# A change to a kernel

A Trainium2 kernel in raw Bass. Each change is traced through the code before it is run; then its result is given, and at the end why.

## The inputs

From the reference program:

~~~python
D_MODEL = 1024
BATCH = 1
SEQ = 512
DEPTH = 2
DEC_BATCH = 8
DEC_SEQ = 8
PAST_LEN = 256
PAGE_SIZE = 128
N_A = DEPTH // 2
N_B = DEPTH - N_A
CONV_W = 31
N_HEADS = 16
N_KV = 4
GROUP = N_HEADS // N_KV
HEAD_DIM = D_MODEL // N_HEADS
KV_W = N_KV * HEAD_DIM
Q_W = N_HEADS * HEAD_DIM
L_CMP = 32
STRIDE = 16
CMP_R = L_CMP // STRIDE
CMP_HID = 2 * HEAD_DIM
L_SEL = 64
TOP_N = 16
WINDOW = 512
Q_BLK = 128
D_FF = (8 * D_MODEL + 3 * 256 - 1) // (3 * 256) * 256
N_MOD = 6 * DEPTH + 4
EPS = 1e-6
FORCE = 1e3
NEG = -1e30
kernel_name = 'yoco_conformer_nsa_decoder_step'
~~~

The reference program's inputs, by name, type and shape:

~~~text
x_prompt: float32 [1, 512, 1024]
x_sample: float32 [8, 8, 1024]
cache_kv: float32 [20, 128, 4, 4, 64]
page_table: int32 [8, 2]
state_win: float32 [8, 256, 2, 4, 64]
state_conv: float32 [1, 8, 30, 1024]
c_prompt: float32 [1, 1024]
c_sample: float32 [8, 1024]
w_ada: float32 [1024, 16384]
b_ada: float32 [16384]
norm_g: float32 [2, 2, 1024]
conv_w_pw1: float32 [1, 1024, 2048]
conv_b_pw1: float32 [1, 2048]
conv_w_dw: float32 [1, 31, 1024]
conv_b_dw: float32 [1, 1024]
conv_ln_g: float32 [1, 1024]
conv_ln_b: float32 [1, 1024]
conv_w_pw2: float32 [1, 1024, 1024]
ffn_w_up: float32 [2, 1024, 5632]
ffn_w_down: float32 [2, 2816, 1024]
kv_norm_g: float32 [1024]
w_kv: float32 [1024, 1536]
w_cmp1: float32 [2, 32, 64, 128]
w_cmp2: float32 [2, 128, 64]
pe_cmp: float32 [2, 32, 64]
nsa_w_in: float32 [1, 1024, 1072]
nsa_w_o: float32 [1, 1024, 1024]
final_norm_g: float32 [1024]
~~~

## The kernel

This version passes the check below. Parts that the changes do not touch are left out, as marked.

~~~python
from contextlib import ExitStack
import concourse.bass as bass
from concourse import mybir
F32 = mybir.dt.float32
F32R = mybir.dt.float32r
I32 = mybir.dt.int32
ACT = mybir.ActivationFunctionType
ALU = mybir.AluOpType
AX = mybir.AxisListType
P = 128
D = 1024
DC = D // P
TP = 512
NB, NT = 8, 8
TS = NB * NT
T = TP + TS
# ... lines 17 to 30 left out
NKS = PAST + TS
# ... lines 32 to 34 left out
NORMS = [(R_NG, 0, 1), (R_NG + 8, 3, 4), (R_KVG, 12, 13), (R_NG + 16, 6, 7), (R_NG + 24, 9, 10), (R_FING, 14, 15)]
# ... lines 36 to 45 left out
def _ffn_units(layer):
    out = []
    for hf in range(2):
        for p in range(FHC):
            out += [(f"up{layer}", 0, DC, hf * FH + p * P, P), (f"up{layer}", 0, DC, FF + hf * FH + p * P, P)]
        out += [(f"down{layer}", hf * FH, FHC, m * P, P) for m in range(DC)]
# ... lines 52 to 64 left out
STEPS = (CW + 3) // 4
# ... lines 66 to 69 left out
STRIP = 512
N_STRIP = 16 * D // STRIP
STRIPS_FIRST = 4
# ... lines 73 to 79 left out
assert STRIPS_FIRST + STRIPS_AHEAD + sum(STRIP_PLAN) + STRIPS_TAIL + STRIPS_LN + STRIPS_PW2 == N_STRIP
RING_ADA = 3
# ... lines 82 to 146 left out
def build(nc, a, o, c):
    ctx = ExitStack()
    with ctx:
        sems = {}
        def S(name):
            if name not in sems:
                sems[name] = ctx.enter_context(nc.semaphore(name))
            return sems[name]
        base = [(nc.sbuf_base + 31) // 32 * 32]
        def at(name, shape, off, dt=F32):
            return nc.alloc_sbuf_tensor_at(name, shape, dt, offset=off)
        def place(name, shape, dt=F32):
            n = 4
            for s in shape[1:]:
                n *= s
            off = base[0]
            base[0] += (n + 31) // 32 * 32
            return at(name, shape, off, dt)
# ... lines 165 to 168 left out
        x = place("x", [P, DC, T])
# ... lines 170 to 206 left out
        mods = place("mods", [P, 16 * DC, 1 + NB])
        rA = region(RING_ADA * 4 * STRIP * 4)
        ada = at("ada", [P, RING_ADA, 4, STRIP], rA)
# ... lines 210 to 221 left out
        nmin = at("nmin", [P, 2, 12], o3 + 896)
        sums = at("sums", [P, 2, 12], o3 + 1024)
        wgt = at("wgt", [P, 2, 12], o3 + 1152)
        assert o3 + 1312 <= rA + RING_ADA * 4 * STRIP * 4
        CPk = at("CPk", [P, 8, 4, NKV, P // 8], rF + 12 * T * 4)
        CPv = at("CPv", [P, 8, 4, NKV, P // 8], rF + 12 * T * 4 + 8192)
        expd = at("expd", [3 * NH, 3, P], rH + 34816)
        Pp = at("Pp", [P, 2, 8, TP], rH)
        Pc = at("Pc", [P, 2, G, NCP], rH + 32768)
        Pcs = at("Pcs", [P, 2, 16], rH + 33792)
        So = at("So", [P, HD], rH + 33920)
        rT = region(2 * T * 4)
        t2 = at("t2", [P, 2, T], rT)
        Cs = [at(f"Cs{i}", [P, 2, 512], off_) for i, off_ in enumerate((rW + 10240, rW + 18432, rR + 10752))]
        Cw = [at(f"Cw{i}", [P, 2, 512], off_) for i, off_ in enumerate((rW + 14336, rW + 22528, rT))]
        rR2 = region(T * 4)
        r = at("r", [P, T], rR2)
        oTs = at("oTs", [P, DC, TS], rR2)
# ... lines 240 to 248 stand in the diff
        stage = at("stage", [P, 2, D], rG)
        P2 = at("P2", [P, 8, 2 * NKV, TP // 16], rG)
        vc_s = at("vc_s", [NCS, NB, NKV, HD], rG)
        taps4 = at("taps4", [P, 2, 4, STEPS, 32], rG)
        ident = place("ident", [P, P])
        ones = place("ones", [P, P])
        vT = place("vT", [P, R_END])
        wdT = place("wdT", [P, CW * DC])
        rB = region(P * 4)
# ... lines 258 to 264 stand in the diff
        acoef = place("acoef", [P, DC, 1 + NB])
        epst = place("epst", [P, 1])
        scrap = place("scrap", [P, 1])
        distc = place("distc", [P, 4, NCP])
        maskc = place("maskc", [P, NCP])
        tmask = place("tmask", [P, NT])
        tabc = place("tabc", [P, NCS])
        rtmp = place("rtmp", [P, 2, TS])
        pgt = place("pgt", [1, NB * NPG], I32)
        qsc = place("qsc", [P, DC])
        slk = place("slk", [P, NH])
        nminS = place("nminS", [P, 2, 3])
        sumsS = place("sumsS", [P, 2, 3])
        wgtS = place("wgtS", [P, 2, 3])
        assert base[0] <= nc.sbuf_usable_end, (base[0], nc.sbuf_usable_end)
        ps = ctx.enter_context(nc.psum_tensor("ps", [P, 8, 512], F32))
        def tile(u, w=P):
            s = 2 * (u % RING)
            return ps[0:w, s:s + 2, 0:HT]
        def halves(ap):
            return ap.rearrange("p (b t) -> p b t", b=2)
        def half(t_, h):
            return t_[:, h * HT:(h + 1) * HT]
        def statsh(h):
            return ps[:, 6 + h, 0:HT]
# ... lines 290 to 296 stand in the diff
        raw_in = [S(f"raw_in{i}") for i in range(RING)]
        hi_ready, lo_ready = S("hi_ready"), S("lo_ready")
        tile_done, tile_free = S("tile_done"), S("tile_free")
        ada_in = [S(f"ada_in{i}") for i in range(3)]
        ada_used, ada_row, ada_tr, ada_ev = S("ada_used"), S("ada_row"), S("ada_tr"), S("ada_ev")
        x_upd = S("x_upd")
        W = {"pw1": a["conv_w_pw1"][0], "pw2": a["conv_w_pw2"][0], "kv": a["w_kv"],
             "in": a["nsa_w_in"][0], "wo": a["nsa_w_o"][0],
             "up0": a["ffn_w_up"][0], "up1": a["ffn_w_up"][1],
             "down0": a["ffn_w_down"][0], "down1": a["ffn_w_down"][1]}
        wada = a["w_ada"].rearrange("(c p) n -> p c n", p=P)
        def load_unit(sp, u, shift=0):
            name, r0, K, c0, w = UNITS[u]
            slot = u % RING
            src = W[name][r0:r0 + K * P, :].rearrange("(c p) n -> p c n", p=P)
            sp.dma_start(raw[:, slot, 0:K, 0:w], src[:, :, bass.ds(c0 + shift, w)]).then_inc(raw_in[slot], 16)
        def load_ada(sp, n):
            if n >= RING_ADA:
                sp.wait_ge(ada_used, n - RING_ADA + 1)
            c0, k0 = ORDER[n // 2] * STRIP, n % 2 * 4
            sp.dma_start(ada[:, n % RING_ADA], wada[:, k0:k0 + 4, c0:c0 + STRIP]).then_inc(ada_in[n % RING_ADA], 16)
        SPLIT_AHEAD = 3
        xi_rows = [P, P, P, P, TS, 120, 120]
# ... lines 320 to 324 left out
        page_rows = a["cache_kv"].rearrange("n (q e) t h d -> n q e (t h d)", e=2)
        win_rows = a["state_win"].rearrange("b (q e) t h d -> b q e (t h d)", e=2)
        kvp = o["kv_prompt"].rearrange("n s t h d -> n s (t h d)")
        kvs = o["kv_sample"].rearrange("b s t h d -> (b s) (t h d)")
        wps = o["win_prompt"].rearrange("b (n s) t h d -> (b n) s (t h d)", s=P)
        wss = o["win_sample"].rearrange("b s t h d -> b s (t h d)")
        CMP_PLAN = {0: [], 1: [], 2: [("bias", 0), ("turn", 0), ("turn", 1)], 3: [("turn", 2), ("turn", 3)],
                    4: [("hidden", 0)], 5: [("keys", 0)], 6: [("turn", 4), ("turn", 5)], 7: [("turn", 6), ("turn", 7)],
                    8: [("hidden", 1)], 9: [("keys", 1)], 10: [("pairs", 0)], 11: [("prompt", 0), ("prompt_out", 0)]}
        RT_PLAN = {0: [], 1: [0], 2: [1, 2], 3: [3, 4], 4: [5, 6], 5: [7, 8], 6: [9, 10, 11], 7: [12, 13, 14]}
        def turned(eng, m):
            j = TURN[m]
            eng.wait_ge(S("pt_act") if j % 2 else S("pt_dve"), j // 2 + 1)
        def smp_done(eng):
            for par in range(2):
                mine = [b for b in range(NB) if TURN[("s_oturn", b, 0)] % 2 == par]
                if mine:
                    turned(eng, ("s_oturn", mine[-1], 0))
        block = ctx.enter_context(nc.Block())
# ... lines 344 to 350 stand in the diff
                while n_ada < min(n, 2 * N_STRIP):
                    load_ada(sp, n_ada)
                    n_ada += 1
            u_next = 0
            def unit():
                nonlocal u_next
                if u_next >= RING:
                    sp.wait_ge(lo_ready, u_next - RING + 1)
                load_unit(sp, u_next)
                u_next += 1
            strips(4)
            unit()
            unit()
            strips(8)
            unit()
            strips(9)
            unit()
            strips(11)
# ... lines 369 to 371 left out
            strips(2 * (STRIPS_FIRST + STRIPS_AHEAD) + RING_ADA)
# ... lines 373 to 378 left out
            def plain(to):
                nonlocal u_next
                while u_next < to:
                    sp.wait_ge(lo_ready, u_next - RING + 1)
                    load_unit(sp, u_next)
                    u_next += 1
            for layer in range(2):
                if layer:
                    plain(U_WO)
                    for b in range(NB):
                        if b < 2:
                            sp.wait_ge(tile_done, U_WO)
                        elif b == 2:
                            sp.wait_ge(S("gs_dve"), 2)
                            sp.wait_ge(S("pt_pe"), TURN[("p_gates", 0, 0)] + 1)
                        else:
                            sp.wait_ge(S("s_pv"), b - 2)
                        for pg in range(NPG):
                            page = sp.value_load(pgt[0:1, b * NPG + pg:b * NPG + pg + 1], min_val=0,
                                                 max_val=a["cache_kv"].shape[0] - 1)
                            n = PG // 2
                            sp.dma_start(Cs[b % 3][pg * n:(pg + 1) * n],
                                         page_rows[bass.ds(page, 1), :, :, 512:1024].rearrange("n q e f -> (n q) e f"))\
                                .then_inc(S(f"s_in{b % 3}"), 16)
                        sp.dma_start(Cw[b % 3][:], win_rows[b]).then_inc(S(f"s_in{b % 3}"), 16)
                    sp.wait_ge(S("s_pv"), NB)
                    plain(U_WO + RING)
                for hf in range(2):
                    u0 = U_FFN[layer] + hf * F_UNITS
                    plain(u0)
                    n = 2 * LOOP_PAIRS
                    with sp.Fori(0, LOOPS) as i:
                        for k in range(n):
                            sp.wait_ge(lo_ready, i * n + (u0 + k - RING + 1))
                            load_unit(sp, u0 + k, shift=i * (LOOP_PAIRS * P))
# ... lines 414 to 417 left out
        def _(pool):
# ... lines 419 to 434 left out
            nc.gpsimd.memset(cpad[:], 0.0).then_inc(S("const"), 1)
# ... lines 436 to 440 left out
            pool.wait_ge(ada_used, 2 * STRIPS_FIRST - 1)
# ... lines 442 to 446 left out
            for j in range(DC):
                if j >= 2:
                    pool.wait_ge(S("cs_pe"), j - 1)
                nc.gpsimd.tensor_tensor(taps4[:, j % 2], sel32[:].unsqueeze(1).unsqueeze(1).to_broadcast([P, 4, STEPS, 32]),
# ... lines 451 to 456 left out
            pool.wait_ge(ada_ev, 16 * DC)
# ... lines 458 to 498 left out
            for tb in range(5):
# ... lines 500 to 504 left out
                else:
                    pool.dma_start(kvs, stage[0:TS, 0, :]).then_inc(S("kv_out0"), 16)
# ... lines 507 to 528 left out
            for tb in range(5):
                n = P if tb < 4 else TS
# ... lines 531 to 535 left out
            pool.wait_ge(S("y_out0"), 48)
            pool.wait_ge(S("y_out1"), 32)
            pool.wait_ge(S("thru"), 16 * (1 + NB))
        @block.scalar
        def _(act):
            A = nc.scalar.activation
            def split_hi(u, ub=None):
                if u >= NU:
                    return
                K, w = UNITS[u][2], UNITS[u][4]
                if ub is None:
                    act.wait_ge(raw_in[u % RING], 16 * (u // RING + 1))
                    if u >= RING:
                        act.wait_ge(tile_done, u - RING + 1)
                else:
                    i, n = ub
                    act.wait_ge(raw_in[u % RING], i * (16 * n // RING) + 16 * (u // RING + 1))
                    act.wait_ge(tile_done, i * n + (u - RING + 1))
                A(wh[:, u % RING, 0:K, 0:w], raw[:, u % RING, 0:K, 0:w], ACT.Copy).then_inc(hi_ready, 1)
# ... lines 555 to 568 stand in the diff
                A(halves(r[:]), stats0, ACT.Sqrt, scale=1.0 / D, bias=epst[:]).then_inc(S("st_rms"), 1)
            def square(g, m):
                act.wait_ge(x_upd, DC * HALF_RES[g] + m + 1)
                if m >= 2:
                    act.wait_ge(S("st_add"), 5 * g + max(m - 2, 1))
                A(t2[:, m % 2, :], x[:, m, :], ACT.Square).then_inc(S("st_sq"), 1)
            def square_half(g, m, h):
                if h == 0:
                    act.wait_ge(S("x_half"), 2 * g + m - DC + 3)
                    act.wait_ge(S("st_add"), 5 * g + m - 2)
                else:
                    act.wait_ge(x_upd, DC * HALF_RES[g] + m + 1)
                A(half(t2[:, m % 2], h), half(x[:, m], h), ACT.Square).then_inc(S("st_sqh"), 1)
            def root_half(g, h):
                act.wait_ge(S("st_ck"), 2 * g + h + 1)
                A(half(r, h), statsh(h), ACT.Sqrt, scale=1.0 / D, bias=epst[:]).then_inc(S("st_rms"), 1)
            def hi_half(g, h, cc):
                k = HALF_NORM[g]
                n = HT if h == 0 else TP - HT
                act.wait_ge(S("n_t"), 2 * DC * g + DC * h + cc + 1)
                dst = Hh if k < 5 else xf
                A(dst[:, cc, h * HT:h * HT + n], t2[:, cc % 2, h * HT:h * HT + n], ACT.Identity,
                  bias=mods[:, NORMS[k][1] * DC + cc, 0:1]).then_inc(S("n_hi"), 1)
            def end_stage(g):
# ... lines 593 to 610 left out
                if g == 3:
                    for tb in range(2):
                        act.wait_ge(S("f_pe"), tb + 1)
                        A(stage[:, tb].rearrange("p (b f) -> p b f", b=2), ps[:, 2 * tb:2 * tb + 2, :], ACT.Copy).then_inc(S("fe_act"), 1)
                else:
                    act.wait_ge(S("n_s"), 3 * g + 3)
                    A(Hh[:, :, TP:T], fs[:], ACT.Copy).then_inc(S("n_hi"), 1)
                for cc in range(DC):
                    hi_half(g, 1, cc)
            def norm3_hi():
                act.wait_ge(tile_done, U_IN)
                act.wait_ge(S("n3_s"), 3)
                A(Hh[:, :, TP:T], fs[:], ACT.Copy).then_inc(S("n3_hi"), 1)
                for cc in range(DC):
                    act.wait_ge(S("n3_t"), cc + 1)
                    A(Hh[:, cc, 0:TP], t2[:, cc % 2, 0:TP], ACT.Identity,
                      bias=mods[:, NORMS[3][1] * DC + cc, 0:1]).then_inc(S("n3_hi"), 1)
# ... lines 628 to 643 left out
            A(cpad[:, :, 0:1 + NB], ps[:, 6, 0:72].rearrange("p (b k) -> p k b", k=DC), ACT.Copy).then_inc(S("vec_act"), 1)
            def block_out(bk, at_=1):
# ... lines 646 to 653 left out
                A(dst, src, ACT.Copy).then_inc(S("xi_act"), 1)
# ... lines 655 to 659 left out
            act.wait_ge(S("xi_dve"), 5)
            act.wait_ge(S("xi_act"), 5)
# ... lines 662 to 673 left out
            def norm0_smp(q):
                act.wait_ge(S("n0_s"), 3 * q + 3)
                A(Hh[:, 4 * q:4 * q + 4, TP:T], fs[:, 4 * q:4 * q + 4], ACT.Copy).then_inc(S("n0_hi"), 1)
            def norm0_hi(cc):
                act.wait_ge(S("n0_t"), cc + 1)
                A(Hh[:, cc, 0:TP], t2[:, cc % 2, 0:TP], ACT.Identity, bias=mods[:, cc, 0:1]).then_inc(S("n0_hi"), 1)
# ... lines 680 to 685 left out
            norm0_hi(3)
            split_hi(2)
            norm0_smp(1)
            for cc in range(4, DC):
                norm0_hi(cc)
            for h in range(2):
                block_out(5, h)
            def sample_rows(j):
                if j == 0:
                    act.wait_ge(S("wd4"), 2)
                    act.wait_ge(S("xi_act"), 9)
                act.wait_ge(tile_free, 2 * (j + 1))
                if j:
                    act.wait_ge(S("cs_pe"), j)
                for g in range(4):
                    for sh in range(4):
                        n = (CW - 1 + NT - sh) * NB
                        A(us4[32 * sh:32 * sh + 32, g, 0:n], u_s[32 * g:32 * g + 32, j, sh:, :].rearrange("p t b -> p (t b)"),
# ... lines 704 to 710 stand in the diff
                for k in range(2):
                    u = 2 * j + k
                    if STRIP_PLAN[u] > 1:
                        strip_out(s_, s_ - 1)
                        s_ += 1
                    if k == 1:
                        act.wait_ge(tile_done, u + 1)
                        if j >= 2:
                            act.wait_ge(tile_free, 2 * (j - 1))
                        else:
                            act.wait_ge(S("n0_lo"), 10)
                        A(halves(t2[:, j % 2, :]), tile(u), ACT.Sigmoid,
                          bias=vT[:, R_B1 + DC + j:R_B1 + DC + j + 1]).then_inc(S("sig"), 1)
                    if u == 1:
                        split_hi(3)
                        strip_out(s_, None)
                        for h in range(2):
                            block_out(6, h)
# ... lines 729 to 745 left out
            A(stage[0:CW - 1, 0, :].rearrange("p (b f) -> p b f", b=2), ps[0:CW - 1, 0:2, :], ACT.Copy).then_inc(S("cr_ev"), 1)
            A(stage[0:TS, 1, :].rearrange("p (b f) -> p b f", b=2), ps[0:TS, 2:4, :], ACT.Copy).then_inc(S("cr_ev"), 1)
            act.wait_ge(S("ln_pe"), DC)
            A(halves(mu[:]), stats0, ACT.Copy, scale=1.0 / D).then_inc(S("ln_mu"), 1)
# ... lines 750 to 753 left out
            A(halves(r[:]), stats0, ACT.Sqrt, scale=1.0 / D, bias=epst[:]).then_inc(S("ln_rms"), 1)
            strip_out(s_, s_ - 1)
            s_ += 1
            for cc in range(DC):
                act.wait_ge(S("ln_t"), cc + 1)
                A(y[:, cc, :], t2[:, cc % 2, :], ACT.Silu, scale=vT[:, R_LNG + cc:R_LNG + cc + 1],
                  bias=vT[:, R_LNB + cc:R_LNB + cc + 1]).then_inc(S("ln_s"), 1)
                act.wait_ge(S("ln_s"), cc + 1)
                A(Hh[:, cc, :], y[:, cc, :], ACT.Copy).then_inc(S("ln_hi"), 1)
# ... lines 763 to 770 left out
            def ffn(layer):
                act.wait_ge(S("n_lo"), 17 * (1 if layer == 0 else 3))
                for hf in range(2):
                    u0 = U_FFN[layer] + hf * F_UNITS
                    q0 = (2 * layer + hf) * FHC
                    for p in range(FHC):
# ... lines 777 to 785 left out
                        A(ah[:, p, :], t, ACT.Copy).then_inc(S("ff_hi"), 1)
                    for m in range(DC - 2 if hf else DC):
                        split_hi(u0 + 2 * FHC + m + SPLIT_AHEAD)
                        if hf:
# ... lines 790 to 793 left out
            def cmp_turn(b):
# ... lines 795 to 797 left out
                A(CPv[:, :, b % 4].rearrange("p f h n -> p h n f"),
                  ps[:, 7, :].rearrange("p (h n f) -> p h n f", h=NKV, f=8), ACT.Copy).then_inc(S("cp_act"), 1)
            def cmp_hidden(g2):
                n = 4 * NKV * NCS
                for t in range(2):
# ... lines 803 to 806 left out
                    A(dst, ps[:, 6 + t, 0:n], ACT.Silu, bias=peb[:, t:t + 1]).then_inc(S("hc"), 1)
            def cmp_bias():
                act.wait_ge(S("hp_pe"), 1)
                A(peb[:], ps[:, 6, 0:2], ACT.Copy).then_inc(S("hc"), 1)
                act.wait_ge(S("hc"), 1)
            def cmp_prompt():
                for t in range(2):
                    act.wait_ge(S("hp_pe"), 2 + t)
                    A(t2[:, 0, P * t:P * t + G * NCP], ps[:, 6 + t, 0:G * NCP], ACT.Silu, bias=peb[:, t:t + 1]).then_inc(S("hc"), 1)
            for f in range(12):
# ... lines 817 to 819 left out
                for what, arg in CMP_PLAN[f]:
                    if what == "bias":
# ... lines 822 to 828 left out
            def rows_out(k):
                tb, g3 = k // 3, k % 3
                n = P if tb < 4 else TS
# ... lines 832 to 838 left out
                A(dst, src, ACT.Copy).then_inc(S("rt_ev"), 1)
                if g3:
                    A(vrow[0:n, tb, g3 - 1].rearrange("p h d -> p (h d)"), src[:, 256:512], ACT.Copy).then_inc(S("rt_ev"), 1)
            norm3_hi()
            act.wait_ge(S("slopes"), 2 * NH)
            for t in range(DC):
# ... lines 845 to 848 left out
                A(halves(qT[:, t, :]), tile(u), ACT.Identity, scale=qsc[:, t:t + 1]).then_inc(S("q_act"), 1)
# ... lines 850 to 854 left out
            def exps(n, a):
                i = KVI(n)[1]
                L, k = P * (i + 1), SLOT[("score", n, a)]
                for par in range(2):
                    s = 2 * (2 * (a // 2) + par) + a % 2
                    act.wait_ge(S("sc"), 2 * k + par + 1)
                    A(Pp[:, n % 2, s, 0:L], Pp[:, n % 2, s, 0:L], ACT.Exp, scale=-1.0, bias=nmin[:, n % 2, s:s + 1],
                      accum_out=sums[:, n % 2, s:s + 1]).then_inc(S("pexp"), 1)
            def evacuate(m):
# ... lines 864 to 867 left out
                if what == "turn":
# ... lines 869 to 871 left out
                    A(PT[0:K, 1, :], src[0:K], ACT.Copy).then_inc(S("pt_act"), 1)
                elif what == "p_gates":
                    A(gates[:].rearrange("p i h r -> p i (h r)"),
                      src[:, 0:4 * 48].rearrange("p (i f) -> p i f", i=4), ACT.Copy).then_inc(S("pt_act"), 1)
                elif what == "vc":
                    A(vc_s[:, 2 * n:2 * n + 2].rearrange("p b h d -> p (b h d)"), src[0:NCS], ACT.Copy).then_inc(S("pt_act"), 1)
                elif what == "s_keys":
                    if n:
                        act.wait_ge(S("sc_pe"), SLOT[("s_score", n - 1, 0)] + 1)
                    A(KT[:, x_], src.rearrange("p (a e q) -> p a e q", a=2, e=2), ACT.Copy).then_inc(S("pt_act"), 1)
                elif what == "s_turn":
                    if n:
                        act.wait_ge(S("s_pv"), n)
                    A(PTs[:, 3 * x_:3 * x_ + 2].rearrange("p a q -> p (a q)"), src[:, 0:256], ACT.Copy).then_inc(S("s_pta"), 1)
                    if x_ == 0:
                        A(PTs[0:NCS, 6], src[0:NCS, 384:512], ACT.Copy).then_inc(S("s_pta"), 1)
                    A(PTs[0:TS, 3 * x_ + 2], src[0:TS, 256:384], ACT.Copy).then_inc(S("pt_act"), 1)
                elif what == "s_oturn":
                    q = src[0:HD, 0:P].rearrange("p (c r t) -> p c r t", c=DC, r=2)
                    A(oTs[0:HD, :, NT * n:NT * n + NT], q[:, :, 0], ACT.Copy).then_inc(S("o_smp"), 1)
                    A(oTs[HD:P, :, NT * n:NT * n + NT], q[:, :, 1], ACT.Copy).then_inc(S("pt_act"), 1)
            for at_, m in enumerate(ATT):
# ... lines 894 to 899 left out
                elif what == "s_score":
                    k = SLOT[m]
                    act.wait_ge(S("s_z"), 5 * n + 1)
                    A(Ps[:, n % 2, 0, :], Ps[:, n % 2, 0, :], ACT.Exp, scale=-1.0, bias=nminS[:, n % 2, 1:2],
                      accum_out=sumsS[:, n % 2, 1:2]).then_inc(S("s_exp"), 1)
                    act.wait_ge(S("sc"), 2 * k + 2)
                    A(Ps[:, n % 2, 1, :], Ps[:, n % 2, 1, :], ACT.Exp, scale=-1.0, bias=nminS[:, n % 2, 2:3],
                      accum_out=sumsS[:, n % 2, 2:3]).then_inc(S("s_exp"), 1)
                    act.wait_ge(S("s_z"), 5 * n + 3)
                    A(Pcs[:, n % 2, 0:NCS], Pcs[:, n % 2, 0:NCS], ACT.Exp, scale=-1.0, bias=nminS[:, n % 2, 0:1],
                      accum_out=sumsS[:, n % 2, 0:1]).then_inc(S("s_exp"), 1)
                elif what == "out" and ITEMS[n][0] == "prompt":
# ... lines 912 to 914 left out
                    A(Oh[:, 2 * kv:2 * kv + 2, P * i:P * i + P],
                      ps[:, 6 + n % 2, 0:2 * P].rearrange("p (g q) -> p g q", g=2), ACT.Copy).then_inc(S("o_hi"), 1)
                elif m in TURN and TURN[m] % 2:
                    evacuate(m)
                if at_ == SPLIT_WO:
                    smp_done(act)
                    A(Oh[:, :, TP:T], oTs[:], ACT.Copy).then_inc(S("os_hi"), 1)
# ... lines 922 to 929 left out
            for tb in range(2, 5):
                n = P if tb < 4 else TS
                act.wait_ge(S("f_pe"), tb + 1)
                act.wait_ge(S(f"y_out{tb % 2}"), 16 * (tb // 2))
                A(stage[0:n, tb % 2, 512:1024], ps[0:n, 2 * (tb % 3) + 1, :], ACT.Copy).then_inc(S("fe_act"), 1)
        @block.vector
        def _(dve):
# ... lines 937 to 946 left out
            def coefficients(k, n):
                g0, sh, sc = NORMS[k]
                dve.wait_ge(ada_ev, 2 * max(4 * (sh + 1), 4 * (sc + 1)))
                V.scalar_tensor_tensor(acoef[:], mods[:, sc * DC:(sc + 1) * DC, :], 1.0,
# ... lines 951 to 967 left out
            def residual_lo(g, m):
                gt = GATES[HALF_RES[g]] * DC + m
                dve.wait_ge(S("tile_half"), 2 * g + m - DC + 3)
                V.scalar_tensor_tensor(x[:, m, 0:HT], tile(end_unit(g) + m - DC + 2)[:, 0, :], mods[:, gt, 0:1],
                                       x[:, m, 0:HT], ALU.mult, ALU.add).then_inc(S("x_half"), 1)
            def residual_hi(g, m):
# ... lines 974 to 977 left out
                V.tensor_tensor(rtmp[:, m % 2, :].rearrange("p (b t) -> p b t", b=NB),
                                t[:, 1, HT - TS:HT].rearrange("p (b t) -> p b t", b=NB),
                                mods[:, gt, 1:].unsqueeze(2).to_broadcast([P, NB, NT]), ALU.mult).then_inc(S("r_s"), 1)
                V.scalar_tensor_tensor(x[:, m, HT:TP], t[:, 1, 0:TP - HT], mods[:, gt, 0:1], x[:, m, HT:TP],
# ... lines 982 to 984 left out
            def end_stage(g):
# ... lines 986 to 996 left out
                def low(h, cc):
                    n = HT if h == 0 else TP - HT
                    if k < 5:
                        dve.wait_ge(S("n_hi"), 17 * g + 9 * h + cc + 1)
                        V.scalar_tensor_tensor(Hl[:, cc, h * HT:h * HT + n], t2[:, cc % 2, h * HT:h * HT + n],
                                               mods[:, sh * DC + cc, 0:1], Hh[:, cc, h * HT:h * HT + n].bitcast(F32),
# ... lines 1003 to 1035 left out
                V.tensor_tensor(f3, f3, r[:, TP:T].unsqueeze(1).to_broadcast([P, DC, TS]), ALU.mult).then_inc(S("n_s"), 1)
                dve.wait_ge(S("n_s"), 3 * g + 2)
                V.tensor_tensor(f4, f4, per_seq(mods[:, sh * DC:(sh + 1) * DC, 1:]), ALU.add).then_inc(S("n_s"), 1)
# ... lines 1039 to 1047 left out
            def norm3():
# ... lines 1049 to 1054 left out
                V.tensor_tensor(fs[:], fs[:], r[:, TP:T].unsqueeze(1).to_broadcast([P, DC, TS]), ALU.mult).then_inc(S("n3_s"), 1)
                dve.wait_ge(S("n3_s"), 2)
                V.tensor_tensor(f4, f4, per_seq(mods[:, sh * DC:(sh + 1) * DC, 1:]), ALU.add).then_inc(S("n3_s"), 1)
# ... lines 1058 to 1066 left out
                for cc in range(DC):
                    dve.wait_ge(S("n3_hi"), cc + 2)
                    V.scalar_tensor_tensor(Hl[:, cc, 0:TP], t2[:, cc % 2, 0:TP], mods[:, sh * DC + cc, 0:1],
# ... lines 1070 to 1072 left out
            def residual(rs, m, u):
# ... lines 1074 to 1077 left out
                V.tensor_tensor(rtmp[:, m % 2, :].rearrange("p (b t) -> p b t", b=NB),
                                t[:, 1, HT - TS:HT].rearrange("p (b t) -> p b t", b=NB),
                                mods[:, g, 1:].unsqueeze(2).to_broadcast([P, NB, NT]), ALU.mult).then_inc(S("r_s"), 1)
                V.scalar_tensor_tensor(x[:, m, 0:HT], t[:, 0, :], mods[:, g, 0:1], x[:, m, 0:HT],
                                       ALU.mult, ALU.add).then_inc(S("r_p"), 1)
                V.scalar_tensor_tensor(x[:, m, HT:TP], t[:, 1, 0:TP - HT], mods[:, g, 0:1], x[:, m, HT:TP],
# ... lines 1084 to 1086 left out
            for bk in range(5):
                dve.wait_ge(S("xi_pe"), bk + 1)
                n = xi_rows[bk]
                V.tensor_copy(x[:, 0:4, bk * P:bk * P + n],
                              ps[:, 2 * ROW_BANK[bk], 0:4 * n].rearrange("p (c t) -> p c t", c=4)).then_inc(S("xi_dve"), 1)
            def add_squares(c0, c1):
                V.tensor_tensor(sqb[:, c0, :], sqb[:, c0, :], sqb[:, c1, :], ALU.add).then_inc(S("st_a0"), 1)
            for cc in (0, 4):
# ... lines 1095 to 1100 left out
                if cc == 0:
# ... lines 1102 to 1104 left out
                    V.tensor_copy(badaT[:], ps[:, 7, 384:512]).then_inc(S("vec_dve"), 1)
# ... lines 1106 to 1109 left out
            dve.wait_ge(S("xi_act"), 5)
            dve.wait_ge(S("xi_dve"), 5)
            dve.wait_ge(S("vec_dve"), 3)
            dve.wait_ge(S("st_r"), 1)
            def norm0(q):
                c4 = slice(4 * q, 4 * q + 4)
                dve.wait_ge(ada_ev, 8 * (q + 1))
                V.scalar_tensor_tensor(acoef[:, c4, :], mods[:, DC + 4 * q:DC + 4 * q + 4, :], 1.0,
# ... lines 1118 to 1126 left out
                V.tensor_tensor(fs[:, c4, :], fs[:, c4, :], r[:, TP:T].unsqueeze(1).to_broadcast([P, 4, TS]), ALU.mult).then_inc(S("n0_s"), 1)
                dve.wait_ge(S("n0_s"), 3 * q + 2)
                V.tensor_tensor(f4, f4, per_seq(mods[:, c4, 1:]), ALU.add).then_inc(S("n0_s"), 1)
# ... lines 1130 to 1134 left out
                def low(cc):
                    dve.wait_ge(S("n0_hi"), cc + q + 2)
                    V.scalar_tensor_tensor(Hl[:, cc, 0:TP], t2[:, cc % 2, 0:TP], mods[:, cc, 0:1],
# ... lines 1138 to 1220 left out
            dve.wait_ge(ada_ev, 8 * 3)
# ... lines 1222 to 1225 left out
            def ffn(layer):
                for hf in range(2):
                    u0 = U_FFN[layer] + hf * F_UNITS
                    q0 = (2 * layer + hf) * FHC
# ... lines 1230 to 1239 left out
                    dve.wait_ge(x_upd, DC * (1 + 3 * layer + hf))
                    for m in range(DC - 2 if hf else DC):
                        u = u0 + 2 * FHC + m
                        residual(1 + 3 * layer + hf, m, u)
                        split_lo(u + SPLIT_AHEAD)
                        if hf:
                            add_square(1 + 2 * layer, m)
            dve.wait_ge(ada_ev, 4 * N_STRIP)
# ... lines 1248 to 1382 left out
            def evacuate(m):
# ... lines 1384 to 1392 left out
                elif what == "s_gates":
                    tm = t2[:, 1, 0:3 * TS].rearrange("p (f t) -> p f t", t=NT)
                    V.tensor_tensor(tm, src[:, 0:3 * TS].rearrange("p (f t) -> p f t", t=NT),
# ... lines 1396 to 1404 left out
                elif what == "s_turn":
# ... lines 1406 to 1410 left out
                    V.tensor_copy(PTs[0:TS, 3 * x_ + 2], src[0:TS, 256:384]).then_inc(S("pt_dve"), 1)
# ... lines 1412 to 1458 left out
            for tb in range(2, 5):
                n = P if tb < 4 else TS
# ... lines 1461 to 1464 left out
        def _(pe):
            M = nc.tensor.matmul
            def tr(out, in_):
                return nc.tensor.transpose(out, in_, ident[0:in_.shape[0], 0:in_.shape[0]])
            def dense(u, hi, lo, ready=None, tiles=1, midway=None, ahead=None):
                K, w = UNITS[u][2], UNITS[u][4]
                pe.wait_ge(lo_ready, u + tiles)
                if u + tiles > RING:
                    pe.wait_ge(tile_free, u + tiles - RING)
                for k in range(K):
                    if ahead:
                        ahead(k)
                    if ready:
                        ready(k)
                    if midway and k == K // 2:
                        midway()
                    for v in range(u, u + tiles):
                        s = v % RING
                        for i, (wt, rt) in enumerate(((wh, hi), (wh, lo), (wl, hi))):
                            for h in range(2):
                                last = M(ps[0:w, 2 * s + h, 0:HT], wt[:, s, k, 0:w], rt[:, k, h * HT:(h + 1) * HT],
                                         start=(k == 0 and i == 0), stop=(k == K - 1 and i == 2))
                        if k == K - 1:
                            last.then_inc(tile_done, 1)
# ... lines 1489 to 1499 stand in the diff
                strip_half(s_, 1)
            convs = 0
            def turn_strip(s_):
                pe.wait_ge(ada_row, s_ + 1)
                if convs:
# ... lines 1505 to 1513 stand in the diff
                last.then_inc(done, 1)
            def stat_half(g, h):
                pe.wait_ge(S("st_addh"), 2 * g + h + 1)
                M(statsh(h), ones[:], half(mu, h), start=True, stop=False)
                pe.wait_ge(S("st_sqh"), 4 * g + 2 * h + 2)
                M(statsh(h), ones[:], half(t2[:, (DC - 1) % 2], h), start=False, stop=True).then_inc(S("st_ck"), 1)
            def block_of(u, k, h, hi, lo, K):
                s = u % RING
                for i, (wt, rt) in enumerate(((wh, hi), (wh, lo), (wl, hi))):
                    last = M(ps[:, 2 * s + h, 0:HT], wt[:, s, k, :], rt[:, k, h * HT:(h + 1) * HT],
                             start=(k == 0 and i == 0), stop=(k == K - 1 and i == 2))
                return last
            def last_pair(g, hi, lo):
                u0 = end_unit(g)
                K = UNITS[u0][2]
                for h in range(2):
                    for u in (u0, u0 + 1):
                        if h == 0:
# ... lines 1532 to 1538 left out
            def first_three(g):
                u0 = end_unit(g) + 2
                pe.wait_ge(lo_ready, u0 + 2)
                pe.wait_ge(tile_free, u0 + 2 - RING)
                for k in range(DC):
                    if k == 3:
                        stat_half(g, 1)
                    pe.wait_ge(S("n_lo"), 17 * g + k + 1)
                    for u in (u0, u0 + 1):
                        block_of(u, k, 0, Hh, Hl, DC)
                pe.wait_ge(lo_ready, u0 + 3)
                pe.wait_ge(tile_free, u0 + 3 - RING)
                for k in range(DC):
                    block_of(u0 + 2, k, 0, Hh, Hl, DC)
                for k in range(DC):
                    pe.wait_ge(S("n_lo"), 17 * g + 9 + k + 1)
                    for u in (u0, u0 + 1):
                        last = block_of(u, k, 1, Hh, Hl, DC)
                        if k == DC - 1:
                            last.then_inc(tile_done, 1)
                for k in range(DC):
                    last = block_of(u0 + 2, k, 1, Hh, Hl, DC)
# ... lines 1561 to 1567 stand in the diff
                n = xi_rows[bk]
                pe.wait_ge(S(f"xi_in{ROW_BUF[bk]}"), 16)
                if ROW_BANK[bk] in ROW_BANK[:bk]:
                    before = max(k for k in range(bk) if ROW_BANK[k] == ROW_BANK[bk])
                    if before < 5:
                        pe.wait_ge(S("xi_dve"), before + 1)
                    pe.wait_ge(S("xi_act"), before + 1 if before < 5 else 2 * before - 3)
                for cc in range(DC):
                    last = tr(ps[:, 2 * ROW_BANK[bk] + cc // 4, (cc % 4) * n:(cc % 4 + 1) * n],
                              rows_in(bk)[:, cc * P:(cc + 1) * P])
                last.then_inc(S("xi_pe"), 1)
            for bk in range(2):
                block_in(bk)
            pe.wait_ge(S("const"), 4)
            pe.wait_ge(S("vec_act"), 1)
            strip_half(0, 0)
            for bk in range(2, 5):
                block_in(bk)
            strip_half(0, 1)
            pe.wait_ge(S("vec_in"), 16 * 8)
            pe.wait_ge(S("wd_in"), 16 * 3)
            tr(ps[:, 7, 0:R_END], rows0[0:R_END, 0, :])
            tr(ps[:, 7, R_END:R_END + 124], rows0[0:124, 1, :])
            tr(ps[:, 7, R_END + 124:R_END + 248], rows0[0:124, 2, :])
            tr(ps[:, 7, 384:512], rows0[:, 3, :]).then_inc(S("vec_pe"), 1)
            strip_half(1, 0)
            strip_half(1, 1)
            pe.wait_ge(S("xi_dve"), 3)
            pe.wait_ge(S("xi_act"), 3)
# ... lines 1597 to 1609 left out
            pe.wait_ge(S("xi_dve"), 5)
            pe.wait_ge(S("xi_act"), 5)
            def normed0(cc):
                pe.wait_ge(S("n0_lo"), cc + 2 + cc // 4)
            def first_strips(k):
                if k == 1:
                    turn_strip(3)
                elif k == 4:
                    block_in(5)
                elif k == 6:
                    strip_half(4, 0)
            s_ = STRIPS_FIRST + STRIPS_AHEAD
            def next_strip():
                nonlocal s_
                strip(s_)
                turn_strip(s_ - 1)
                s_ += 1
            def sample_conv(j):
                pe.wait_ge(S("taps_in"), j + 1)
# ... lines 1629 to 1635 stand in the diff
            strip_half(4, 1)
            block_in(6)
            pe.wait_ge(S("xi_act"), 9)
            for u in range(2, U_PW2):
                dense(u, Hh, Hl, midway=next_strip if STRIP_PLAN[u] > 1 else None)
                if u in CONV_AT:
                    pe.wait_ge(ada_ev, 4 * (s_ - 1))
                    sample_conv(CONV_AT[u])
                    convs += 1
                if STRIP_PLAN[u]:
                    next_strip()
            pe.wait_ge(ada_ev, 4 * (s_ - 1))
            sample_conv(DC - 2)
            convs += 1
            next_strip()
            pe.wait_ge(tile_free, U_PW2)
            for cc in range(DC):
                tr(ps[0:CW - 1, cc // 4, (cc % 4) * P:(cc % 4 + 1) * P], u_p[:, cc, TP:TP + CW - 1])
            for cc in range(DC):
                last = tr(ps[0:TS, 2 + cc // 4, (cc % 4) * P:(cc % 4 + 1) * P],
# ... lines 1656 to 1662 left out
            pe.wait_ge(ada_ev, 4 * (s_ - 1))
# ... lines 1664 to 1691 left out
            def ffn(layer):
                for hf in range(2):
                    u0 = U_FFN[layer] + hf * F_UNITS
                    q0 = (2 * layer + hf) * FHC
                    if hf == 0:
                        first_three(2 * layer)
                    for p in range(RING * (hf == 0), 2 * FHC):
# ... lines 1699 to 1701 left out
                    updated(u0 + 2 * FHC, ah, al, 1 + 2 * layer if hf else None, ready, 1)
            ffn(0)
            w1s = (w1k, w1v)
            def cmp_bias():
                pe.wait_ge(S("w1_in"), 32)
                pe.wait_ge(S("st_rms"), 5)
                for t in range(2):
                    for j in range(LC // 2):
                        last = M(ps[:, 6, t:t + 1], w1s[t][:, j, :], vT[:, R_PE + 16 * t + j:R_PE + 16 * t + j + 1],
# ... lines 1711 to 1713 left out
            def cmp_turn(b):
# ... lines 1715 to 1721 left out
                for t in range(2):
                    for h in range(NKV):
                        last = tr(ps[:, 6 + t, h * P:(h + 1) * P], Cb[b % 2][:, NKV * t + h].rearrange("p e d -> p (e d)"))
                last.then_inc(S("ct_pe"), 1)
            def cmp_hidden(g2):
# ... lines 1727 to 1729 left out
                for t, cp in enumerate((CPk, CPv)):
                    for j in range(LC // 2):
                        last = M(ps[:, 6 + t, 0:n], w1s[t][:, j, :],
# ... lines 1733 to 1735 left out
            def cmp_keys(g2):
                n = 4 * NKV * NCS
                pe.wait_ge(S("hc"), 2 + 2 * g2)
                M(ps[0:HD, 6, 0:n], w2t[:, 0, :], t2[:, 1, 0:n], start=True, stop=True).then_inc(S("kc_pe"), 1)
            def cmp_prompt():
# ... lines 1741 to 1743 left out
                for t in range(2):
                    for j in range(LC // 2):
                        last = M(ps[:, 6 + t, 0:G * NCP], w1s[t][:, j, :],
# ... lines 1747 to 1749 left out
            def cmp_prompt_out():
                pe.wait_ge(S("hc"), 7)
                M(ps[0:HD, 6, 0:G * NCP], w2t[:, 0, :], t2[:, 0, 0:G * NCP], start=True, stop=True).then_inc(S("kc_pe"), 1)
                for h in range(NKV):
                    last = M(ps[0:NCP, 7, h * HD:(h + 1) * HD], t2[:, 0, P + h * NCP:P + (h + 1) * NCP], w2t[:, 1, :],
# ... lines 1755 to 1758 left out
            for f in range(12):
                if f >= RING:
                    dense(U_KV + f, Hh, Hl)
                for what, arg in CMP_PLAN[f]:
                    if what == "bias":
# ... lines 1764 to 1774 left out
            def rows(k):
                tb, g3 = k // 3, k % 3
                n = P if tb < 4 else TS
                if k >= 2:
                    pe.wait_ge(S("rt_ev"), 5 * ((k - 2) // 3) + (1, 3, 5)[(k - 2) % 3])
                for ff in range(4):
                    last = tr(ps[0:n, 6 + k % 2, ff * P:(ff + 1) * P], kvT[:, KV_SLOT[4 * g3 + ff], tb * P:tb * P + n])
# ... lines 1782 to 1789 left out
            def scores(n, a):
# ... lines 1791 to 1795 left out
                for par in range(2):
                    rows_ = slice(64 * par, 64 * par + 64)
                    keys = kvT if kv % 2 == par else Ksw
                    last = M(ps[:, 2 * (k % 2) + par, 0:L], qT[rows_, 2 * kv + a // 2, P * i:P * i + P],
                             keys[rows_, 2 * br + kv // 2, 0:L], start=True, stop=True)
                last.then_inc(S("sc_pe"), 1)
            def cmp_scores(n):
# ... lines 1803 to 1806 left out
                for g in range(G):
                    rows_ = slice(64 * (g % 2), 64 * (g % 2) + 64)
                    last = M(ps[:, 2 * (k % 2) + g % 2, g // 2 * NCP:(g // 2 + 1) * NCP], qT[rows_, 2 * kv + g // 2, P * i:P * i + P],
# ... lines 1810 to 1816 left out
            def turn(m):
# ... lines 1818 to 1825 left out
                for g in range(G):
                    src = Pp[:, n % 2, 2 * g + br, kb * P:(kb + 1) * P] if br < 2 else Pc[:, n % 2, g, :]
                    last = tr(ps[0:K, bank, g * P:(g + 1) * P], src)
                last.then_inc(S("pt_pe"), 1)
            def product(n, x_):
# ... lines 1831 to 1839 left out
                for par in range(2):
                    last = M(ps[64 * par:64 * par + 64, 6 + it % 2, 0:2 * P], v,
# ... lines 1842 to 1844 left out
            def s_keys(m):
# ... lines 1846 to 1849 left out
                for kp in range(2):
                    for par in range(2):
                        q = (2 * kp + par) * P
                        last = tr(ps[:, bank, q:q + P], rows_[b % 3][:, par, kp * P:(kp + 1) * P])
                last.then_inc(S("pt_pe"), 1)
            def s_scores(b):
# ... lines 1856 to 1862 left out
                for br in range(2):
                    for kv in range(NKV):
                        b64, o32 = 64 * (kv % 2), 32 * kv
                        M(ps[o32:o32 + 32, bank + br, 0:PAST], q[kv],
                          KT[b64:b64 + 64, br, kv // 2].rearrange("p e q -> p (e q)"), start=True, stop=True)
                    for kv in range(NKV):
                        b64, o32 = 64 * (kv % 2), 32 * kv
                        M(ps[o32:o32 + 32, bank + br, PAST:NKS], q[kv], kvT[b64:b64 + 64, 2 * br + kv // 2, TP:T],
                          start=True, stop=True)
                for kv in range(NKV):
                    b64, o32 = 64 * (kv % 2), 32 * kv
                    last = M(ps[o32:o32 + 32, bank, NKS:NKS + NCS], q[kv], kcT_s[b64:b64 + 64, kv // 2, b, :],
                             start=True, stop=True)
                last.then_inc(S("sc_pe"), 1)
            def s_turn(m):
# ... lines 1878 to 1882 left out
                for kb in range(3):
                    K = P if kb < 2 else TS
                    last = tr(ps[0:K, bank, kb * P:(kb + 1) * P], Ps[:, b % 2, br, kb * P:kb * P + K])
                if br == 0:
                    last = tr(ps[0:NCS, bank, 384:512], Pcs[:, b % 2, 0:NCS])
                last.then_inc(S("pt_pe"), 1)
            def s_product(b):
# ... lines 1890 to 1897 left out
                for x_ in range(7):
                    for kv in range(NKV):
# ... lines 1900 to 1902 left out
                        elif x_ % 3 == 2:
                            lhs, rhs = PTs[0:TS, x_, o32], vrow[0:TS, 4, x_ // 3, kv, :]
                        else:
                            lhs, rhs = PTs[:, x_, o32], (Cs, Cw)[x_ // 3][b % 3][:, x_ % 3, 256 + 64 * kv:320 + 64 * kv]
                        last = M(ps[o32, 6 + it % 2, 384:384 + HD], lhs, rhs, start=(x_ == 0), stop=(x_ == 6))
                last.then_inc(S("s_pv"), 1)
            def s_out_turn(m):
# ... lines 1910 to 1912 left out
                tr(ps[0:HD, bank, 0:P], So[:]).then_inc(S("pt_pe"), 1)
# ... lines 1914 to 1917 left out
            for m in ATT:
# ... lines 1919 to 1937 left out
                elif what == "s_gates":
# ... lines 1939 to 1941 left out
                    for br in range(3):
                        last = M(ps[:, bank, TS * br:TS * br + TS], expd[:, br, :], t2[0:3 * NH, 0, TP:T], start=True, stop=True)
                    last.then_inc(S("pt_pe"), 1)
                elif what == "p_gates":
                    bank = free_turn(m)
                    for i in range(4):
                        last = tr(ps[:, bank, 48 * i:48 * i + 48], t2[0:3 * NH, 0, P * i:P * i + P])
                    last.then_inc(S("pt_pe"), 1)
                elif what == "vc":
# ... lines 1951 to 1954 left out
                    for e_ in range(2):
                        for h in range(NKV):
                            q = NCS * (NKV * (2 * n + e_) + h)
                            last = M(ps[0:NCS, bank, e_ * 256 + HD * h:e_ * 256 + HD * h + HD],
# ... lines 1959 to 1964 left out
            def turn_final(tb, cc):
                n = P if tb < 4 else TS
                return tr(ps[0:n, 2 * (tb % 3) + cc // 4, (cc % 4) * P:(cc % 4 + 1) * P], xf[:, cc, tb * P:tb * P + n])
# ... lines 1968 to 1988 left out
def shape_constants():
# ... lines 1990 to 2011 left out
    sel = np.zeros((P, 1 + NB))
    for g in range(4):
        sel[32 * g + np.arange(1 + NB), np.arange(1 + NB)] = 1
    return {"ident": np.eye(P).astype(f), "sel": sel.astype(f), "dist": dist.astype(f), "distc": distc.astype(f),
# ... lines 2016 to 2035 left out
~~~

## The check

Each version is built for the chip and then run in the instruction-level simulator with its race detector on. The run must end, and the outputs must be finite and agree with the reference within bounds. A version can fail by a data race, a semaphore race, a deadlock, NaN or inf, wrong values, a read of memory that it has not written, or a refusal by the build. The simulator fills memory that was never written with NaN and refuses most reads of bytes that still belong to an earlier tile.

## Change 1, to the kernel above

~~~diff
--- before.py
+++ after.py
@@ -240,9 +240,8 @@
         rMu = region(T * 4)
         mu = at("mu", [P, T], rMu)
         dist = at("dist", [P, TP], rMu)
-        adarow = at("adarow", [P, STRIP], rMu)
         rS = region(DC * TS * 4)
-        ada_rows = (adarow, at("adarow2", [P, STRIP], rS))
+        ada_rows = [at(f"adarow{i}", [P, 4, P], (rMu, rS)[i]) for i in range(2)]
         fs = at("fs", [P, DC, TS], rS)
         qs = at("qs", [P, 2, NB, G, NT], rS)
         rG = region(2 * D * 4)
@@ -258,7 +257,6 @@
         badaT = at("badaT", [P, P], rB)
         w2t = at("w2t", [P, 2, HD], rB)
         cpad = place("cpad", [P, DC, 32])
-        sel = place("sel", [P, 1 + NB])
         sel32 = place("sel32", [P, 32])
         wd4 = place("wd4", [P, 4, STEPS, DC])
         peb = place("peb", [P, 2])
@@ -290,7 +288,9 @@
         def end_unit(g):
             return [U_PW2, U_FFN[0] + F_UNITS + 2 * FHC, U_WO, U_FFN[1] + F_UNITS + 2 * FHC][g] + DC - 2
         def row_of(s_):
-            return ada_rows[s_ >= STRIPS_FIRST + 2]
+            return ada_rows[s_ >= STRIPS_FIRST + 2][:, s_ % 4, :]
+        def strip_bank(s_):
+            return ps[:, 6, s_ % 2 * P:s_ % 2 * P + P]
         def smp_cols(t_):
             return t_[:, 1, HT - TS:HT].rearrange("p (b t) -> p b t", b=NB)
         stats0 = ps[:, 4:6, 0:HT]
@@ -344,7 +344,6 @@
         @block.sync
         def _(sp):
             sp.dma_start(ident[:], c["ident"]).then_inc(S("id_in"), 16)
-            sp.dma_start(sel[:], c["sel"]).then_inc(S("id_in"), 16)
             n_ada = 0
             def strips(n):
                 nonlocal n_ada
@@ -555,14 +554,14 @@
             def strip_out(s_, turned):
                 if s_ is not None:
                     act.wait_ge(ada_used, 2 * s_ + 2)
-                    if s_:
-                        act.wait_ge(ada_tr, s_)
-                    A(row_of(s_)[:], ps[:, 6, :], ACT.Copy).then_inc(ada_row, 1)
+                    if s_ >= 4:
+                        act.wait_ge(ada_tr, s_ - 3)
+                    A(row_of(s_), strip_bank(s_), ACT.Copy).then_inc(ada_row, 1)
                 if turned is not None:
                     act.wait_ge(ada_tr, turned + 1)
                     for k in range(4):
                         q = 4 * ORDER[turned] + k
-                        A(mods[:, q, :], ps[:, 7, 16 * k:16 * k + 9], ACT.Identity, bias=badaT[:, q:q + 1]).then_inc(ada_ev, 1)
+                        A(mods[:, q, :], ps[:, 7, 32 * k:32 * k + 9], ACT.Identity, bias=badaT[:, q:q + 1]).then_inc(ada_ev, 1)
             def root0():
                 A(scrap[:], epst[:], ACT.Sqrt).then_inc(S("st_tb"), 1)
                 act.wait_ge(S("st_c0"), 2)
@@ -704,7 +703,7 @@
                           ACT.Copy).then_inc(S("us4_in"), 1)
             def sample_out(j):
                 act.wait_ge(S("cs_pe"), j + 1)
-                A(y[:, j, TP:T].rearrange("p (b t) -> p t b", b=NB), ps[:, 7, TS:2 * TS].rearrange("p (t b) -> p t b", b=NB),
+                A(y[:, j, TP:T].rearrange("p (b t) -> p t b", b=NB), ps[:, 7, 2 * P:2 * P + TS].rearrange("p (t b) -> p t b", b=NB),
                   ACT.Identity, bias=vT[:, R_BDW + j:R_BDW + j + 1]).then_inc(S("cs_ev"), 1)
             s_ = STRIPS_FIRST
             for j in range(DC):
@@ -1489,11 +1488,12 @@
             def strip_half(s_, hf):
                 n = 2 * s_ + hf
                 pe.wait_ge(ada_in[n % RING_ADA], 16 * (n // RING_ADA + 1))
-                if hf == 0 and s_:
-                    pe.wait_ge(ada_row, s_)
-                for g in range(4):
-                    last = M(ps[32 * g:32 * g + 32, 6, :], cpad[:, 4 * hf + g, :], ada[:, n % RING_ADA, g, :],
-                             start=(hf == 0), stop=(hf == 1))
+                if hf == 0 and s_ >= 2:
+                    pe.wait_ge(ada_row, s_ - 1)
+                for k in range(4):
+                    for g in range(4):
+                        last = M(strip_bank(s_)[32 * g:32 * g + 32], cpad[:, 4 * hf + k, :], ada[:, n % RING_ADA, k, g * P:g * P + P],
+                                 start=(hf == 0 and k == 0), stop=(hf == 1 and k == 3))
                 last.then_inc(ada_used, 1)
             def strip(s_):
                 strip_half(s_, 0)
@@ -1505,9 +1505,7 @@
                     pe.wait_ge(S("cs_ev"), convs)
                 if s_:
                     pe.wait_ge(ada_ev, 4 * s_)
-                for k in range(4):
-                    last = M(ps[:, 7, 16 * k:16 * k + 9], row_of(s_)[:, P * k:P * k + P], sel[:], start=True, stop=True)
-                last.then_inc(ada_tr, 1)
+                tr(ps[:, 7, 0:P], row_of(s_)).then_inc(ada_tr, 1)
             def sum_chunk(src, cc, done, n=DC, bank=6):
                 for h in range(2):
                     last = M(ps[:, bank + h, 0:HT], ones[:], src[:, h * HT:(h + 1) * HT], start=(cc == 0), stop=(cc == n - 1))
@@ -1561,7 +1559,7 @@
                 last.then_inc(tile_done, 1)
             def normed3(cc):
                 pe.wait_ge(S("n3_lo"), cc + 2)
-            pe.wait_ge(S("id_in"), 32)
+            pe.wait_ge(S("id_in"), 16)
             pe.wait_ge(S("c_silu"), 1)
             tr(ps[:, 6, 0:72], rows0[0:72, 4, :]).then_inc(S("c_pe"), 1)
             def block_in(bk):
@@ -1629,7 +1627,7 @@
                 pe.wait_ge(S("us4_in"), 16 * (j + 1))
                 for i in range(STEPS):
                     for g in range(4):
-                        last = M(ps[32 * g:32 * g + 32, 7, TS:2 * TS], taps4[:, j % 2, g, i, :],
+                        last = M(ps[32 * g:32 * g + 32, 7, 2 * P:2 * P + TS], taps4[:, j % 2, g, i, :],
                                  us4[:, g, 4 * i * NB:(4 * i + NT) * NB], start=(i == 0), stop=(i == STEPS - 1))
                 last.then_inc(S("cs_pe"), 1)
             dense(0, Hh, Hl, normed0, tiles=2, ahead=first_strips)
~~~

### Trace

1. Hunks in order.
- Lines 240 to 248: one `adarow`/`adarow2` pair of [P, 512] becomes `ada_rows`, two [P, 4, P] tensors on rMu and rS.
- 258: `sel` removed.
- 290: `row_of` picks slot `s_ % 4`; `strip_bank(s_)` is bank 6, columns 0:128 or 128:256 by parity.
- 344: the DMA of `sel` on `id_in` removed.
- 555: `strip_out` copies 128 columns; its `ada_tr` wait becomes s_-3 from s_=4; bank 7 is read at 32k.
- 704 and 1629: the sample convolution moves to bank 7, columns 256:320.
- 1489: `strip_half` loops k and g and waits for `ada_row` s_-1 from s_=2.
- 1505: `turn_strip` is one transpose into bank 7, columns 0:128.
- 1561: `id_in` wait 32 becomes 16.

2. Space and slots. [P, 4, P] in fp32 is 4*128*4 = 2048 bytes. rMu has 576*4 = 2304 and rS has 8*64*4 = 2048, so both fit. `sel` is removed, so the total shrinks. Strips 0 to 5 use rMu slots 0,1,2,3,0,1; strips 6 and later use rS slots 2,3,0,1. Strip 4 overwrites slot 0 after `ada_tr` >= 1, which is the turn of strip 0. Strip 10 overwrites rS slot 2 after `ada_tr` >= 7, the turn of strip 6. Closed.

3. rS also holds `fs`. Does the weaker `ada_tr` wait let strip 6 overwrite `fs` too soon? The copy of strip 6 still waits `ada_used` >= 14, raised by `strip_half(6, 1)`. `first_strips` runs only to strip 4 and `strip_half(4, 1)` follows `dense(0, ...)`, whose `normed0` waits reach `n0_lo` 7+2+1 = 10. So strip 6 is computed after the low parts of norm 0. Closed by that wait.

4. Arithmetic. Before, quadrant g held the partial sum of chunks 4hf+g over 512 columns, and `sel` added the quadrants. Now quadrant g accumulates `cpad[:, 4 * hf + k, :]` against `ada[..., k, g * P:g * P + P]` for k=0..3 and hf=0,1, the whole sum over 8 chunks for column block g. Row 32g+b is block g, batch b. The transpose puts it at column 32g+b, and `ps[:, 7, 32 * k:32 * k + 9]` reads it with `badaT` column q = 4*ORDER+k. Feature and batch indices agree. Rows 9..31 of each quadrant come from `cpad` columns cleared by `nc.gpsimd.memset(cpad[:], 0.0)`, so no NaN reaches the transpose.

5. Accumulation flags. For each quadrant the first matmul, hf=0 and k=0, has start; the other seven add. The Trainium skill's PSUM page states that start clears bits over bank x quadrant, not data. With g inner, each start is in its own quadrant, and strip s-1 is finished in PE order before strip s starts. The other half of the bank keeps its data. No value is lost by the flags.

6. Operands. The transpose input is [128, 128] fp32 with a full identity, output one bank of PSUM. The matmul outputs start at partitions 0, 32, 64, 96 with 32 stationary columns, as before. `id_in` now receives 16 from `ident` and the wait is 16. Another wait on `id_in` in a left-out line cannot be judged.

7. Bank 7. `turn_strip` waits `cs_ev` for the convolutions done and `ada_ev` 4*s_ before writing 0:128; the convolution writes 256:320 after `pe.wait_ge(ada_ev, 4 * (s_ - 1))`. Turn and convolution touch disjoint columns, 0:128 and 256:320. Both waits nevertheless keep a PE write away from an ACT read in this one bank. Closed.

8. Bank 6. The old code had `if hf == 0 and s_: pe.wait_ge(ada_row, s_)`: strip s started only once strip s-1 had been copied out. Now `if hf == 0 and s_ >= 2: pe.wait_ge(ada_row, s_ - 1)`. Is strip s-1 still ordered before strip s by something else?

First trip, s=1: no wait on `ada_row`. After `strip_half(0, 1)` PE waits for `vec_in` and `wd_in`, both DMA counts, does four transposes into bank 7, then `strip_half(1, 0)` waits `ada_in[2]` for n=2, also a DMA count. That load has n=2 < RING_ADA=3, so even the loader waits for nothing from the copy. ACT waits `ada_used` >= 2 and copies `strip_bank(0)`, bank 6 columns 0:128, all 128 partitions. PE meanwhile writes bank 6 columns 128:256 in quadrants 0 to 3. No printed wait orders the pair.

9. A middle trip through `next_strip`: `strip(s)` is issued, then `turn_strip(s-1)`. The previous call's `turn_strip(s-2)` waited `ada_row` >= s-1, which means strips up to s-2 are copied. The new wait asks the same number and adds nothing. The copy of strip s-1 is first waited for by `turn_strip(s-1)`, after all of strip s. Where a convolution falls between, `ada_ev` >= 4*(s-1) comes from `strip_out(s-1, s-2)`, whose copy precedes its evictions on ACT, so those trips are ordered. That does not cover strip 1 against strip 0.

10. Do disjoint columns make this harmless? The PSUM page says TensorE writing and ScalarE reading one bank x quadrant collide even at disjoint columns, raise `PSUM_COLLISION`, and may return wrong reads. Guarding must be by bank or bank x quadrant. The two strips share bank 6 and all four quadrants, so parity of columns gives no protection. The removed wait was the guard.

11. Deadlock: every changed wait asks for a smaller count than before, and increments per strip are unchanged at two `ada_used`, one `ada_row`, one `ada_tr`, four `ada_ev`. No cycle arises from these lines.

12. Weighing. Layout, sums, slots and counts are right. The one fault is that strip s on TensorE may write bank 6 while ScalarE copies strip s-1 out of it, already at strips 0 and 1 and before any output exists. Bytes are disjoint, so a checker that judged by bytes alone would stay quiet, which keeps some chance of a pass. With the bank as the unit of conflict, the forecast is a PSUM bank conflict.

Verdict before the run: it fails with a data race (chance of passing: 30 in 100).

### Result

The version failed with a data race.

~~~text
PsumBankConflict: PSUM bank conflict (core 0): Activation READ(ps) and the earlier PE WRITE(ps) both use PSUM bank 6, partitions 0-31, and nothing orders them: the earlier instruction is PE instruction #82 and engine Activation is only synchronized with PE instructions through #73.
Prior Instruction I-7182 :  PE Matmult out=[dt.float32@ps_set+3200:[[4096, 32], [1, 128]]] in=[dt.float32@ada_79_set+4608:[[6144, 128], [1, 128]], dt.float32@cpad_125_set+32:[[256, 128], [1, 32]]] start_tensor_calc=False stop_tensor_calc=False tile_size=(128, 32) tile_position=(0, 0) 
Current Instruction I-1685 : ACT Activation wait:S[ada_used]>=2 out=[dt.float32@adarow0_111_set:[[512, 128], [1, 128]]] in=[dt.float32@ps_set+3072:[[4096, 128], [1, 128]], 0, 1, 0] func=ActivationFunctionType.Copy  update:S[ada_row]++1
~~~

## Trying a fix

Steps 8 and 10 found this: Activation's copy under `ada_used` >= 2 reads bank 6 beside PE writes, and Activation is synchronized only through PE #73, not #82. Waiting in `strip_half`, shared by all strips, for `ada_row` >= s_ supplies the missing order before strip s_.

~~~diff
--- before.py
+++ after.py
@@ -1489,6 +1489,6 @@
                 n = 2 * s_ + hf
                 pe.wait_ge(ada_in[n % RING_ADA], 16 * (n // RING_ADA + 1))
-                if hf == 0 and s_ >= 2:
-                    pe.wait_ge(ada_row, s_ - 1)
+                if hf == 0 and s_:
+                    pe.wait_ge(ada_row, s_)
                 for k in range(4):
                     for g in range(4):
~~~

Strip s_ on PE now starts only after the copies of all earlier strips, so bank 6 has one user at a time. The copy of strip s_-1 needs only finished matmuls and `ada_tr` >= s_-4, weaker than the kernel that passed, so no cycle is expected. Slots, space and counts stay as traced. The remaining risk is a left-out reader of `id_in` or a bank 7 user that the first conflict hid. Chance of passing: 88 in 100.

The patched version passed the check.

The run confirms that the restored wait closes the conflict and that no second fault was hidden; the patched version was not run on a chip. The patch cures the fault. It gives up the overlap of one strip's first matmuls with the copy of the strip before, so the two column halves of bank 6 no longer buy any. The forecast's worry over `id_in` was a guess at left-out lines, and nothing came of it.

## Why change 1 failed

The deciding rule is stated by the Trainium skill's PSUM page: TensorE writing and ScalarE reading one bank and quadrant must be ordered, even at disjoint columns. In the kernel before change 1, `pe.wait_ge(ada_row, s_)` under `if hf == 0 and s_:` protected the pair. On a chip the overlap would raise `PSUM_COLLISION` and may return wrong reads.

The trace in hindsight. The forecast was right. Step 8 decided it by comparing the old and new wait for strip 1, and step 10 supplied the bank rule. The failing run settles step 12's doubt whether the checker judges by bytes alone: its message names the bank and the partitions, and the two column ranges are disjoint.

Step 9 looks only at the waits in `next_strip` and around the convolution. It leaves out those of `dense`, which stand between two strips; whether they order a copy rests in part on left-out lines. The message reports only strips 0 and 1, so the overlap at later strips was not shown.

Step 11 holds if a dropped wait counts as a smaller one: strip 1 loses its `ada_row` wait in `strip_half`, and strips 1 to 3 lose their `ada_tr` wait in `strip_out`. The patched version restores the first, keeps the second dropped, and ran to its end. Step 6 left other `id_in` waits open, in left-out lines; the same run shows that none of them hangs.

To carry over. When a change splits one PSUM bank between two buffers by columns and relaxes a wait between two engines that access them, such as TensorE's next write and ScalarE's copy, check order by bank and quadrant, starting with the first trips, where the loop has no earlier waits to lean on.
